# A change to a kernel

A Trainium2 kernel in Tile. Each change is traced through the code before it is run; then its result is given, and at the end why.

## The inputs

From the reference program:

~~~python
D_MODEL = 2048
BATCH = 1
SEQ = 256
DEPTH = 1
DEC_BATCH = 8
DEC_SEQ = 4
PAST_LEN = 2048
PAGE_SIZE = 128
MIX_WIDTH = D_MODEL
GLA_WIDTH = MIX_WIDTH // 2
HGRN_WIDTH = MIX_WIDTH - GLA_WIDTH
GLA_HEADS = 4
GLA_DK = GLA_WIDTH // 2 // GLA_HEADS
GLA_DV = GLA_WIDTH // GLA_HEADS
GLA_RANK = 16
GLA_TAU = 16.0
HGRN_EXPAND = 128
HGRN_HEADS = HGRN_WIDTH // HGRN_EXPAND
HGRN_DI = HGRN_WIDTH // HGRN_HEADS
D_FF = ((8 * D_MODEL // 3 + 255) // 256) * 256
CHUNK = 64
EPS = 1e-6
IN_SIZES = (GLA_HEADS * GLA_DK,
            GLA_HEADS * GLA_DK,
            GLA_WIDTH,
            GLA_RANK,
            GLA_WIDTH,
            HGRN_HEADS * HGRN_EXPAND,
            HGRN_HEADS * HGRN_EXPAND,
            HGRN_WIDTH,
            HGRN_WIDTH)
IN_WIDTH = sum(IN_SIZES)
kernel_name = "hymba_gla_hgrn2_macaron_step"
_drawn_inputs = setup_inputs
def setup_inputs(seed: int = 0) -> dict:
    key = jax.random.key(seed)
    ks = jax.random.split(key, 16)
    f32 = jnp.float32
    def nrm(k, shape, scale):
        return jax.random.normal(k, shape, f32) * scale
    return {
        "x_prompt": nrm(ks[0], (BATCH, SEQ, D_MODEL), 1.0),
        "x_sample": nrm(ks[1], (DEC_BATCH, DEC_SEQ, D_MODEL), 1.0),
        "state_gla": nrm(ks[2], (DEPTH, DEC_BATCH, GLA_HEADS, GLA_DK, GLA_DV), 1.0),
        "state_hgrn": nrm(ks[3], (DEPTH, DEC_BATCH, HGRN_HEADS, HGRN_EXPAND, HGRN_DI), 1.0),
        "norm_gains": 1.0 + nrm(ks[4], (DEPTH, 6, D_MODEL), 0.02),
        "ffn1_w_in": nrm(ks[5], (DEPTH, D_MODEL, 2 * D_FF), D_MODEL ** -0.5),
        "ffn1_w_out": nrm(ks[6], (DEPTH, D_FF, D_MODEL), D_FF ** -0.5),
        "ffn2_w_in": nrm(ks[7], (DEPTH, D_MODEL, 2 * D_FF), D_MODEL ** -0.5),
        "ffn2_w_out": nrm(ks[8], (DEPTH, D_FF, D_MODEL), D_FF ** -0.5),
        "mix_w_in": nrm(ks[9], (DEPTH, D_MODEL, IN_WIDTH), D_MODEL ** -0.5),
        "gla_w_gate_up": nrm(ks[10], (DEPTH, GLA_RANK, GLA_HEADS * GLA_DK), GLA_RANK ** -0.5),
        "gla_b_gate": nrm(ks[11], (DEPTH, GLA_HEADS * GLA_DK), 0.01),
        "gla_norm": 1.0 + nrm(ks[12], (DEPTH, GLA_DV), 0.02),
        "hgrn_gamma": nrm(ks[13], (DEPTH, HGRN_HEADS * HGRN_EXPAND), 0.1),
        "hgrn_norm": 1.0 + nrm(ks[14], (DEPTH, HGRN_DI), 0.02),
        "mix_w_out": nrm(ks[15], (DEPTH, MIX_WIDTH, D_MODEL), MIX_WIDTH ** -0.5),
    }
def setup_inputs(seed=0):
    import zlib
    import numpy as np
    out = dict(_drawn_inputs(seed))
    spreads = {}
    factors = {'gla_b_gate': 8.0, 'gla_norm': 5.893, 'hgrn_norm': 5.808}
    for name, (base, spread) in spreads.items():
        noise = np.random.default_rng([zlib.crc32(name.encode()), seed]).standard_normal(out[name].shape)
        drawn = base * np.exp(spread * noise) if base else spread * noise
        out[name] = __import__('jax').numpy.asarray(drawn.astype(out[name].dtype))
    for name, factor in factors.items():
        out[name] = (out[name] * factor).astype(out[name].dtype)
    return out
~~~

## The kernel

This version passes the check below. Parts that the changes do not touch are left out, as marked.

~~~python
import math
from contextlib import ExitStack
import concourse.bass as bass
import concourse.tile as tile
from concourse import mybir
from concourse.masks import make_identity
from concourse._compat import with_exitstack
F32 = mybir.dt.float32
F32R = mybir.dt.float32r
U8 = mybir.dt.uint8
AF = mybir.ActivationFunctionType
ALU = mybir.AluOpType
PSUM = bass.MemoryType.PSUM
P = 128
TP = 256
TS = 32
T = TP + TS
# ... lines 18 to 20 left out
KT = D // P
# ... lines 22 to 26 left out
QSCALE = 128.0 ** -0.5
# ... lines 28 to 32 left out
class Weights:
# ... lines 34 to 39 left out
        self.behind = None
# ... lines 41 to 62 left out
    def fill(self):
# ... lines 64 to 66 left out
        for _ in self.pieces(1):
            pass
    def pieces(self, n):
# ... lines 70 to 77 left out
        for j in range(n):
# ... lines 79 to 82 left out
            i2 = self.nc.vector.tensor_tensor(l[:, a, c], raw[:, a, c], h[:, a, c].bitcast(F32), op=ALU.subtract).ins
# ... lines 84 to 86 left out
        more = self.split in self.extra_units
        held = sum((i in self.extra_units) == more for i in range(self.used, self.split))
        return held < (2 if more else HL_BUFS)
    def ahead(self, most=99):
        if self.behind is not None:
            ins, self.behind = self.behind, None
            with self.tc.issue_after(ins):
                self.ahead(most)
            return
        self.fill()
        while self.split < len(self.srcs) and self.room() and most:
            self.part()
            self.fill()
            most -= 1
# ... lines 101 to 107 left out
def trunk_kernel(ctx, tc, x_prompt, x_sample, state_gla, state_hgrn, norm_gains, f1_in, f1_out, f2_in, f2_out,
# ... lines 109 to 111 left out
    V, S, G, PE = nc.vector, nc.scalar, nc.gpsimd, nc.tensor
    const = ctx.enter_context(tc.tile_pool(name="const", bufs=1))
    xpool = ctx.enter_context(tc.tile_pool(name="xpool", bufs=1))
    rawp = ctx.enter_context(tc.tile_pool(name="rawp", bufs=RAW_BUFS))
    hlp = ctx.enter_context(tc.tile_pool(name="hlp", bufs=HL_BUFS))
# ... lines 117 to 132 left out
    def act(out, in_, func, **kw):
        act_set(func)
        ins = S.activation(out, in_, func, **kw).ins
        order(ins, cur["load"])
        cur["users"].append(ins)
        return ins
    def mmtile(name):
        return mmp.tile([P, 512], F32, name=name, tag="mm")
    def auxtile(name):
        return aux.tile([P, 512], F32, name=name, tag="aux")
    W = Weights(tc, rawp, hlp)
    def block_units(w, col, k0, nk, width=512):
        per = 1024 // width
# ... lines 146 to 173 left out
    for kind, g in HORDER:
        if kind == "hi":
# ... lines 176 to 182 left out
    ffn2_start = len(W.srcs)
# ... lines 184 to 186 left out
    onesD = const.tile([P, P], F32, name="onesD")
    G.memset(onesD, 1.0 / D)
# ... lines 189 to 191 left out
    gate = const.tile([P, 3], F32, name="gate")
# ... lines 193 to 196 left out
    FIRST = 2
# ... lines 198 to 200 left out
    EARLY = 4
    x = [xpool.tile([P, T], F32, name=f"x{k}") for k in range(KT)]
    yg = [xpool.tile([P, 4, T], F32, name=f"y{k}") for k in range(4)]
    y = [yg[k // 4][:, k % 4, :] for k in range(KT)]
    xh = [xpool.tile([P, T], F32R, name=f"xh{k}") for k in range(KT)]
    xl = [xpool.tile([P, T], F32R, name=f"xl{k}") for k in range(KT)]
    rt = xpool.tile([P, T], F32, name="rt")
# ... lines 208 to 212 left out
    def split_to(parts, src, col):
        i1 = S.activation(parts[0], src, AF.Copy, scale=col).ins
        i2 = V.scalar_tensor_tensor(parts[1], src, col, parts[0].bitcast(F32), op0=ALU.mult, op1=ALU.subtract).ins
# ... lines 216 to 219 left out
    ldp = first.enter_context(tc.tile_pool(name="ld", bufs=6, side="right"))
    stage = ldp.tile([96, P], F32, name="stage", bufs=1)
    stage2 = ldp.tile([P, P], F32, name="stage2", bufs=1)
# ... lines 223 to 229 left out
    def load_x(j):
        c = slice(j * TP, (j + 1) * TP)
        xin = ldp.tile([P, 2, TP], F32, name=f"xin{j}", tag="xin")
        nc.sync.dma_start(xin, x_prompt[0, :, c].rearrange("(t p) c -> p t c", p=P))
        xins.append(xin)
    xs = ldp.tile([P, TURNED[0] * P], F32, name="xs", bufs=1)
# ... lines 236 to 240 left out
    W.load_row(0)
    W.load_row(1)
    load_x(1)
    load_s(TP, 3 * TP)
    W.load_row(0)
    W.load_row(1)
    load_x(2)
    W.load()
    load_x(3)
    load_s(3 * TP, TURNED[0] * P)
    load_x(4)
    def warm(n):
        ps = auxtile("warm")
        for _ in range(n):
            PE.matmul(ps[:, 0:P], onesD, onesD, start=True, stop=True)
    warm(7)
    tp = auxtile("tp_prm")
    PE.transpose(tp[:, 0:96], stage, ident[0:96, 0:96])
    V.tensor_copy(prm[:, 0:96], tp[:, 0:96])
    def x_tile(k):
        if k in TURNED:
            ins = split_x(0, k)
            if k + 3 in TURNED:
                with tc.issue_after(ins[1]):
# ... lines 265 to 268 left out
        tp = auxtile(f"tp_x{k}")
        for t in range(2):
            PE.transpose(tp[:, t * P:(t + 1) * P], xin[:, t, c], ident)
        PE.transpose(tp[:, TP:TP + P], xs[:, k * P:(k + 1) * P], ident)
        ins = split_to((xh[k], xl[k]), tp[:, 0:T], gain(0, k))
# ... lines 274 to 281 left out
        with tc.issue_after(ins[0]), tc.issue_after(ins[1]):
            copy()
        if k + 3 in TURNED:
            with tc.issue_after(ins[1]):
# ... lines 286 to 289 left out
    xb = ldp.tile([P, len(TURNED), T // TS, TS], F32, name="xb", bufs=1)
# ... lines 291 to 301 left out
    def x_first(k):
        with tc.issue_after(product[0]) if k >= FIRST else ExitStack():
            ins = x_tile(k)
        if k < 4:
            if k % 2 == 0:
                unit.append(W.pieces(2 if k else 4))
            for _ in range(2 if k < FIRST else 1):
                with tc.issue_after(ins[0]), tc.issue_after(ins[1]):
                    ins = next(unit[-1])
            if copies:
                with tc.issue_after(ins[0]), tc.issue_after(ins[1]):
                    copies.pop()()
        if k % 2 == 1:
            if k >= 3:
                with tc.issue_after(ins[0]), tc.issue_after(ins[1]):
                    W.ahead(1)
            W.fill()
            if k == 5:
                with tc.issue_after(G.tensor_copy(xb[:, 0, 0, 0:1], x[4][:, 0:1]).ins):
                    load_blocks()
            if k // 2 + 5 < TURNED[0] // 2:
                with tc.issue_after(W.last[W.loaded - 1]):
# ... lines 324 to 326 left out
        ins = x_first(k)
    warm(3)
    with tc.issue_after(ins[1]):
        V.tensor_scalar(hg1[:, 0:KT], prm[:, 16:32], 0.5, None, op0=ALU.mult)
        V.tensor_scalar(hg1[:, KT:], prm[:, 80:96], 0.5, None, op0=ALU.mult)
        V.tensor_copy(onesR, onesD)
    def prm2():
        tp = auxtile("tp_prm2")
        PE.transpose(tp[:, 0:P], stage2, ident)
# ... lines 336 to 338 left out
        V.tensor_tensor(lb, gam, gam, op=ALU.max)
        V.tensor_tensor(lb, gam, lb, op=ALU.subtract)
        act(lb, lb, AF.Exp)
        V.reciprocal(omlb, lb)
        V.tensor_tensor(omlb, lb, omlb, op=ALU.mult)
        V.tensor_tensor(lb, omlb, omlb, op=ALU.subtract)
# ... lines 345 to 366 left out
        ps = auxtile(name)
# ... lines 368 to 376 left out
        V.tensor_tensor(l, src, h.bitcast(F32), op=ALU.subtract)
        return h, l
    def rstd(dst, parts, name, tmps=None):
# ... lines 380 to 387 left out
        act(r, r, AF.Exp, scale=-0.5)
        S.activation(t, r, AF.Square, scale=0.5 ** 0.5)
        S.activation(n, r, AF.Copy, scale=-1.0)
        V.scalar_tensor_tensor(t, ms[:, 0:T], EPS, t, op0=ALU.add, op1=ALU.mult)
        return V.scalar_tensor_tensor(dst, t, -1.5, n, op0=ALU.add, op1=ALU.mult).ins
    class PreNorm:
        def __init__(self, name, update, ahead, at):
            self.name, self.update, self.ahead, self.at, self.late = name, update, ahead, at, []
            self.tmps = None
        def tick0(self, k):
            for j in range(k + self.ahead, min(KT, k + self.ahead + 1)):
                self.split = self.update(j)
        def tick1(self, k):
            if k < 8:
                with tc.issue_after(self.split[0]), tc.issue_after(self.split[1]):
                    for j in (2 * k, 2 * k + 1):
                        sq_add(x[j], j)
                    if k == 7:
                        self.parts = high_low(acc)
            if k == self.at:
                ins = rstd(rt, self.parts, self.name, self.tmps and self.tmps())
                behind = [G.memset(gate[:, 0:1], 0.0).ins, V.tensor_copy(gate[:, 1:2], epst).ins,
                          S.activation(gate[:, 2:3], epst, AF.Copy).ins]
                self.behind = behind
                with ExitStack() as es:
                    for i in behind:
                        order(i, ins)
                        es.enter_context(tc.issue_after(i))
                    for f in self.late:
                        f()
    class Fill:
        def __init__(self, pool, name, gains, gnext, some, ahead):
            self.gnext, self.name, self.some, self.ahead = gnext, name, some, ahead
# ... lines 421 to 430 left out
        def products(self, mm, ps):
            self.ps = auxtile(self.name)
            n = 0
            for dst, parts in ((ps, self.tiles[0]), (self.ps[:, 0:T], self.tiles[1])):
                for k in range(EARLY):
                    for ready in mm(dst, k, parts[k], dst is not ps and k == EARLY - 1):
                        with ExitStack() as es:
                            if n >= self.some:
                                es.enter_context(tc.issue_after(self.mean if n < self.some + 5 else self.row))
                            ins = ready().ins
                        if n < self.ahead:
# ... lines 442 to 445 left out
        def scaled(self):
            self.sum = sqp.tile([P, T], F32, name="fsum", tag="pn")
            S.activation(self.sum, self.ps[:, 0:T], AF.Copy)
            V.tensor_tensor(self.sum, self.sum, self.scale[:, 0:T], op=ALU.mult)
        def total(self, ps):
            V.tensor_tensor(self.sum, self.sum, ps, op=ALU.add)
            return self.sum
    def post_norm(gcol, gnext, lasts, name, fill):
        parts = [[sq[:, c:c + P] for c in (0, P, T - P)] for sq in (acc, *(sq for sq, _ in lasts))]
        rc, inss = mean_cols(auxtile(name), parts, 0, 3, True)
        fill.old_mean, fill.mean = inss[0], inss[-1]
        if name != "postm":
            with tc.issue_after(lasts[-1][1]):
                W.ahead(1)
        def update(k):
            V.tensor_tensor(y[k], y[k], fill.scale[:, 0:T], op=ALU.mult)
            ins = V.scalar_tensor_tensor(x[k], y[k], gcol(k), x[k], op0=ALU.mult, op1=ALU.add).ins
            return *split_x(gnext, k), ins
        def go():
            fill.scale, fill.row = spread(rc, name + "s")
            for k in range(UPDATED):
                with ExitStack() as es:
                    if k == 1:
                        es.enter_context(tc.issue_after(ins[2]))
                    ins = update(k)
                if k == AHEAD:
                    W.behind = ins[0]
        fill.go = go
        return update
    product = [None]
    def block(name, nk, rhs, evac, width=512, tick=None, tail=1, hold=False, most=99, fill=None, late=0, byk=()):
        nf, per = width // P, 1024 // width
        nu = nk // per
        ps = [mmtile(f"{name}_{f}") for f in range(nf)]
        ws = [W.next() for _ in range(EARLY // per)] if fill else []
        def mm3(dst, w, f, k, parts, start, stop):
            a, c = k % per, slice(f * P, f * P + P)
            yield lambda: PE.matmul(dst, w[0][:, a, c], parts[0], start=start, stop=False)
            yield lambda: PE.matmul(dst, w[0][:, a, c], parts[1], start=False, stop=False)
            yield lambda: PE.matmul(dst, w[1][:, a, c], parts[0], start=False, stop=stop)
        def mm(w, f, k):
            if not fill or f or k >= EARLY:
                for ready in mm3(ps[f][:, 0:T], w, f, k, rhs(k), k == 0, k == nk - 1):
                    product[0] = ready().ins
        if fill:
            fill.products(lambda dst, k, parts, stop: mm3(dst, ws[k // per], 0, k, parts, k == 0, stop), ps[0][:, 0:T])
        for u in range(nu - tail):
            w = ws.pop(0) if ws else W.next()
            if u not in byk:
                for f in range(nf):
                    for k in range(u * per, (u + 1) * per):
                        mm(w, f, k)
                    if tick is not None and f % 2:
                        tick(u * per + f // 2)
            for k in range(u * per, (u + 1) * per) if u in byk else ():
                if fill and k < UPDATED:
                    fs = range(1 if k < EARLY else 0, nf)
                    threes = [list(mm3(ps[f][:, 0:T], w, f, k, rhs(k), k == 0, False)) for f in fs]
# ... lines 504 to 506 left out
                    with tc.issue_after(product[0]):
                        for three in threes:
                            product[0] = three[1]().ins
                elif k < late:
                    threes = [list(mm3(ps[f][:, 0:T], w, f, k, rhs(k), k == 0, False)) for f in range(nf)]
                    for ready in [r for t in threes for r in t[:2]] + [t[2] for t in threes]:
                        product[0] = ready().ins
                else:
                    for f in range(nf):
                        mm(w, f, k)
                if tick is not None:
                    tick(k)
            W.ahead(most)
            if fill and u == 5:
                fill.scaled()
        ws = [W.next() for _ in range(tail)]
        ks = range((nu - tail) * per, nk)
        ticked = 0
        for f in range(nf):
            for k in ks:
                mm(ws[k // per - (nu - tail)], f, k)
            evac(f, fill.total(ps[f][:, 0:T]) if fill and f == 0 else ps[f][:, 0:T])
            while tick is not None and (ticked + 1) * nf <= (f + 1) * len(ks):
                tick(ks[ticked])
                ticked += 1
        if not hold:
            W.ahead()
    def xrhs(k):
        return xh[k], xl[k]
    def ffn(tag, gcol, gnext, pn, before, fill=None):
        final = gnext is None
        border = []
        with ExitStack() as pools:
            fp = pools.enter_context(tc.tile_pool(name=f"ffn{tag}", bufs=2))
            hid, final_tiles = {}, []
            def do_in(c):
                hh = fp.tile([P, 4, T], F32R, name=f"hh{tag}_{c}", tag="hh")
                hl = fp.tile([P, 4, T], F32R, name=f"hl{tag}_{c}", tag="hl")
                hid[c] = (hh, hl)
                gs = []
                def gate(g):
                    def run():
                        V.tensor_tensor(g, g, rt, op=ALU.mult)
                        act(g, g, AF.Silu)
                    return run
                def ev_gate(f, ps):
                    g = fp.tile([P, T], F32, name="g", tag="g", bufs=6)
                    gs.append(g)
                    if c == 0:
                        W.behind = S.activation(g, ps, AF.Copy).ins
                        pn.late.append(gate(g))
                    else:
                        V.tensor_tensor(g, ps, rt, op=ALU.mult)
                        act(g, g, AF.Silu)
                def ev_up(f, ps):
                    u = fp.tile([P, T], F32, name="u", tag="u", bufs=3)
                    V.tensor_tensor(u, ps, rt, op=ALU.mult)
                    V.tensor_tensor(u, u, gs[f], op=ALU.mult)
                    S.activation(hh[:, f, :], u, AF.Copy)
                    V.tensor_tensor(hl[:, f, :], u, hh[:, f, :].bitcast(F32), op=ALU.subtract)
                if c == 0:
                    block(f"gate{tag}_0", KT, xrhs, ev_gate, tick=pn.tick0, most=1 if final else 0, fill=fill,
                          late=0 if final else FIRST, byk=range(KT))
                    before.close()
                    if not final:
                        border.append(Border(mixer_start, hg1, gnext, 5, 2))
                else:
                    block(f"gate{tag}_{c}", KT, xrhs, ev_gate, byk={1: (2,), 2: (0,)}.get(c, ()))
                if final and c == 0:
                    last_pool()
                block(f"up{tag}_{c}", KT, xrhs, ev_up, tick=pn.tick1 if c == 0 else None,
                      byk=(0,) if c < 3 else ())
            lasts, zs, blocks = [], [], []
            def last_pool():
                zp = pools.enter_context(tc.tile_pool(name="last", bufs=1, side="right", reuse_waits="tile"))
                for n in ("z", "x"):
                    final_tiles.append((zp.tile([P, KT, 2, P], F32, name=f"{n}T"), zp.tile([P, D // 4], F32, name=f"{n}S")))
                final_tiles.append(zp)
            def blocks32():
# ... lines 586 to 594 left out
            def move32(g, dst, dsts, queues):
                b32, bs32 = blocks[-1]
                n = 0
                for b in range(4):
                    rows, cols = slice(b * TS, (b + 1) * TS), slice(b * TS, (b + 1) * TS)
                    for q in range(4):
                        queues[n % len(queues)].dma_start(
                            dst[q * TS:(q + 1) * TS, 4 * g:4 * g + 4, :, cols].rearrange("p k t c -> p (k t) c"),
# ... lines 603 to 606 left out
            def by_token(src, k, dst, dsts):
                tp = auxtile("tp_f")
                for t in range(2):
                    PE.transpose(tp[:, t * P:(t + 1) * P], src[:, t * P:(t + 1) * P], ident)
                S.activation(dst[:, k], tp[:, 0:TP].rearrange("p (t c) -> p t c", c=P), AF.Copy)
            def samples(zss, dsts):
                tp = auxtile("tp_s")
                for f, z in enumerate(zss):
                    PE.transpose(tp[0:TS, f * P:(f + 1) * P], z[:, TP:T], ident)
                S.activation(dsts[3 * TS:P, :], tp[0:TS, :], AF.Copy)
            def do_out(c, n):
                hs = [hid.pop(c + i) for i in range(n)]
                if final:
                    zt, xt = final_tiles[0:2]
                end = c + n == NCH
                if end:
                    act_set(AF.Sqrt)
                    if not final:
                        border[0].fill.old()
                for o in range(4):
                    def ev(f, ps):
# ... lines 628 to 630 left out
                        elif final and end and k == KT - 1:
                            sq = sqp.tile([P, T], F32, name="sq", tag="sq")
                            with ExitStack() as es:
                                for r in (slice(0, P), slice(P, T)):
                                    V.tensor_tensor(y[k][:, r], ps[:, r], y[k][:, r], op=ALU.add)
                                    ins = V.tensor_tensor(sq[:, r], y[k][:, r], y[k][:, r], op=ALU.mult).ins
                                    es.enter_context(tc.issue_after(ins))
# ... lines 638 to 640 left out
                        if end and not (final and k == KT - 1):
# ... lines 642 to 644 left out
                        if end:
                            if not final:
                                border[0].fill.new(k)
                            elif k < KT - 1:
                                z = fp.tile([P, T], F32, name="z", tag="z", bufs=4)
                                S.activation(z, y[k], AF.Copy, scale=gcol(k))
# ... lines 651 to 658 left out
                    block(f"out{tag}_{c}_{o}", 4 * n, lambda k: [t[:, k % 4, :] for t in hs[k // 4]], ev,
                          tail=2 if end and o == 3 else 1, hold=end and o == 3)
# ... lines 661 to 683 left out
    def finish(last, rest, zt, xt):
# ... lines 685 to 687 left out
        def total(cols, t, start, stop):
            return PE.matmul(mss[t % 2][:, t:t + 1], cols, onesD[:, 0:1], start=start, stop=stop, skip_group_check=True).ins
        def scale(t):
# ... lines 691 to 705 left out
        behind = scale(2)
# ... lines 707 to 722 left out
    def mixer(pn, border):
        with ExitStack() as mx:
            gp = mx.enter_context(tc.tile_pool(name="gp", bufs=2))
            cst = mx.enter_context(tc.tile_pool(name="cst", bufs=1))
            tmp = mx.enter_context(tc.tile_pool(name="tmp", bufs=2))
            pn.tmps = lambda: [tmp.tile([P, T], F32, name=f"rs{t}", tag=t, bufs=1 if t == "z" else 2) for t in ("z", "lsg", "ls")]
            sp = []
            def scan_pool():
                border.pools.close()
                sp.append(mx.enter_context(tc.tile_pool(name="scan", bufs=2, side="right", reuse_waits="tile")))
                its.append(sp[0].tile([P, 256], F32, name="it", bufs=1))
                spares.append(sp[0].tile([P, 4, T], F32, name="vx", bufs=1))
# ... lines 735 to 744 left out
            its, vs32, qm, spares = [], [], [], []
# ... lines 746 to 753 left out
            araw = tmp.tile([P, KT, 16], F32, name="araw", tag="ls")
            with tc.issue_after(pre1.behind[2]):
                S.dma_start(araw, mi[:, 2048:2064].rearrange("(k p) c -> p k c", p=P))
            G.memset(ahl[:, 512:].bitcast(F32), 0.0)
            def scale_lr():
                with tc.issue_after(pn.split[0]), tc.issue_after(pn.split[1]):
                    V.tensor_tensor(ag, araw, prm[:, 2 * KT:3 * KT].unsqueeze(2).broadcast_to([P, KT, 16]), op=ALU.mult)
            def setup():
                mi32 = sp[0].tile([P, 576], mybir.dt.int32, name="mi32", tag="Q", bufs=1)
                bm32 = tmp.tile([96, NB], mybir.dt.int32, name="bm32", tag="qs")
# ... lines 764 to 775 left out
                some = tmp.tile([P, 1], mybir.dt.int32, name="some", tag="v3", bufs=4)
                V.tensor_reduce(some, mi32[:, 128:192], axis=mybir.AxisListType.X, op=ALU.max)
                G.tensor_tensor(far, mi32[:, 192:256], some.broadcast_to([P, 64]), op=ALU.mult)
# ... lines 779 to 793 left out
                for dv in (256, 128):
                    S.activation(ones[dv], onesD, AF.Copy, scale=float(D // dv))
            pn.late.append(setup)
# ... lines 797 to 799 left out
            def group_tiles(nm):
                return {n: gp.tile([P, 2, T], F32, name=f"{n}_{nm}", tag=n) for n in ("q", "k", "f")}
            def vtiles(nm):
                vs32.append(vs32.pop(0))
                return (gp.tile([P, 4, 2, P], F32, name=f"V{nm}", tag="V"), vs32[-1],
                        gp.tile([96, 512], F32R, name=f"Vs{nm}", tag="Vs"))
            turns = []
            def ev_v(Vt, V32, Vs, g, spare):
                vg = yg[g]
                flat = spare.rearrange("p f c -> p (f c)")
                b32 = flat[:, 0:4 * TP].rearrange("p (q n c) -> p q n c", q=4, c=TS)
                bs32 = flat[:, 4 * TP:].rearrange("p (f c) -> p f c", c=TS)
                def turn32(f):
                    def run():
                        for i in (f, f + 1):
                            V.transpose(b32[:, :, 2 * i:2 * i + 2, :], vg[:, i, 0:TP].rearrange("p (t q c) -> p q t c", t=2, q=4))
                        if f:
                            V.transpose(bs32, vg[:, :, TP:T])
                    return run
                def move32(b, sample):
                    rows = cols = slice(b * TS, (b + 1) * TS)
                    def run():
                        if sample:
                            for n in range(4):
                                r = slice(n * TS, (n + 1) * TS)
                                G.dma_start(V32[0:TS].rearrange("p (f c) -> p f c", c=P)[:, :, r], bs32[r])
                        for q in range(4):
                            G.dma_start(Vt[q * TS:(q + 1) * TS, :, :, cols].rearrange("p f t c -> p (f t) c"), b32[rows, q])
                    return run
                def ev(f, ps):
                    V.tensor_tensor(vg[:, f, :], ps, rt, op=ALU.mult)
                    if f == 3:
                        turns.append(turn32(0))
                        turns.append(turn32(2))
                        turns.extend(move32(b, b == 0) for b in range(4))
                return ev
            def log_sigmoid(out, z):
                e = tmp.tile([P, T], F32, name="ls", tag="ls")
                S.activation(e, z, AF.Abs)
                act(e, e, AF.Exp, scale=-1.0)
                act(e, e, AF.Ln, bias=1.0)
                V.scalar_tensor_tensor(out, z, 0.0, e, op0=ALU.min, op1=ALU.subtract)
            def scan(d, Vt, V32, Vs, gla, ytile0, s0, sp_out, ss_out):
# ... lines 843 to 847 left out
                fs, c = [d["f"]], 0
                F = sp[0].tile([P, 2, 278], F32, name="F", tag="F", bufs=1)
                for n in (144, 72, 32, 16, 8, 4, 2):
                    fs.append(F[:, :, c:c + n])
# ... lines 852 to 855 left out
                def load_state():
                    if loads:
                        a, b0 = loads.pop(0)
                        t = sp[0].tile([P, nb, dv], F32, name="s0", tag="s0", bufs=8)
                        with tc.issue_after(W.last[W.loaded - 3]):
# ... lines 861 to 865 left out
                def lay(lv, src):
                    h = 1 << lv
                    W.behind = S.activation(R[:, :, lv, :].rearrange("p a (n k) -> p a n k", k=h), halves(src, h, True),
                                            AF.Copy).ins
                def quarters(ps, queries):
                    for j in range(4):
                        i, a = j // 2, j % 2
                        for b in range(4):
                            t, q = i * P + b * TS, queries(i, a, b)
                            n = q.shape[-1] * (q.shape[-2] if len(q.shape) > 2 else 1)
                            PE.matmul(ps[b * TS:(b + 1) * TS, j * n:(j + 1) * n], k[:, a, t:t + TS], q,
                                      start=j == 0, stop=True, skip_group_check=True)
                def put_masked(src, h, m):
                    dst = Db.rearrange("p j (n two k) -> p j n two k", two=2, k=h)[:, :, :, 1, :]
                    mv = mk[:, m, :].rearrange("p (n k) -> p n k", k=h)
                    V.copy_predicated(dst, mv.unsqueeze(1).broadcast_to(dst.shape),
# ... lines 882 to 886 left out
                def score01():
                    ps = auxtile("sc01")
                    quarters(ps, lambda i, a, b: R[:, a, :, i * 64 + b * 16:i * 64 + (b + 1) * 16])
                    v = ps[:, P:P + 64].rearrange("p (i a c) -> p i a c", i=2, a=2)
                    for a in range(2):
                        for b in range(4):
                            PE.matmul(v[b * TS:(b + 1) * TS, :, a, :], one32,
                                      own[:, a, 0:P].rearrange("p (i c) -> p i c", i=2)[:, :, b * 16:(b + 1) * 16],
                                      start=False, stop=True, skip_group_check=True)
                    for a in range(2):
                        c = 192 + a * 16
                        PE.matmul(ps[0:TS, c:c + 16], one32, own[:, a, P:P + 16],
                                  start=False, stop=True, skip_group_check=True)
                        c = 224 + a * TS
                        PE.matmul(ps[0:TS, c:c + TS], k[:, a, TP:T], R[:, a, :, P:P + TS // 2],
                                  start=False, stop=True, skip_group_check=True)
                    return ps
                def put01(ps):
                    for lv in range(2):
                        put_masked(ps[:, 0:P].rearrange("p (j l c) -> p j l c", j=4, l=2)[:, :, lv], 1 << lv, lv)
                    dst = Db.rearrange("p j (n two) -> p j n two", two=2)[:, :, :, 0]
                    V.copy_predicated(dst, mk[:, 7, :].unsqueeze(1).broadcast_to(dst.shape),
                                      ps[:, P:P + 64].rearrange("p (j c) -> p j c", j=4))
                def put01_sample(ps):
                    dst = Ds[0:TS].rearrange("p a (n two) -> p a n two", two=2)[:, :, :, 0]
                    V.copy_predicated(dst, mk[0:TS, 7, :].unsqueeze(1).broadcast_to(dst.shape),
                                      ps[0:TS, 192:224].rearrange("p (a c) -> p a c", a=2))
                    for lv in range(2):
                        h = 1 << lv
                        dst = Ds[0:TS].rearrange("p a (n two k) -> p a n two k", two=2, k=h)[:, :, :, 1, :]
# ... lines 917 to 1107 left out
                def final(hs):
# ... lines 1109 to 1134 left out
                def inter_b():
                    for i in range(2):
                        c0 = TP + i * TS
                        PE.matmul(pos[0][1][:, c0:c0 + TS], its[0][:, i * P:(i + 1) * P], sel, start=False, stop=True,
                                  skip_group_check=True)
# ... lines 1140 to 1152 left out
                def norm_b(a):
                    mss[a] = auxtile("hms")
                    for j in range(2):
                        PE.matmul(mss[a][:, 0:T], ones[dv], sqs[a][j], start=j == 0, stop=j == 1)
                def norm_c(a):
                    r0 = tmp.tile([P, T], F32, name="r0", tag="lsg")
                    r1 = tmp.tile([P, T], F32, name="r1", tag="ls")
                    act(r0, mss[a][:, 0:T], AF.Ln, bias=epst)
                    act(r0, r0, AF.Exp, scale=-0.5)
# ... lines 1162 to 1177 left out
                for hs in heads:
# ... lines 1179 to 1192 left out
                    final(hs)
# ... lines 1194 to 1203 left out
            def tick(k=None):
# ... lines 1205 to 1221 left out
            def written(i):
                while gens and gens[0][0] <= i or later and i == 9:
                    tick()
            def ev_gla(d, first):
                def ev(f, ps):
                    dst = d["q"][:, f, :] if f < 2 else d["k"][:, f - 2, :]
                    scale = QSCALE if f < 2 else 1.0
                    if first:
                        S.activation(dst, ps, AF.Copy)
                        pn.late.append(lambda: V.scalar_tensor_tensor(dst, dst, scale, rt, op0=ALU.mult, op1=ALU.mult))
                    else:
                        V.scalar_tensor_tensor(dst, ps, scale, rt, op0=ALU.mult, op1=ALU.mult)
                return ev
            def a_lr():
                ps = mmtile("a_lr")
                for k in range(KT):
                    q = k % 4 * TS
                    PE.matmul(ps[q:q + 16, 0:T], ag[:, k, :], x[k], start=k < 4, stop=k >= KT - 4)
                G.memset(alr32[0:32, :], 0.0)
                S.activation(alr32[0:16, :], ps[0:16, 0:T], AF.Copy)
                for q in range(TS, P, TS):
                    V.tensor_tensor(alr32[0:16, :], alr32[0:16, :], ps[q:q + 16, 0:T], op=ALU.add)
            def lr_parts():
                V.tensor_tensor(alr32[0:16, :], alr32[0:16, :], rt[0:16, :], op=ALU.mult)
                S.activation(alr[0:32, :], alr32[0:32, :], AF.Copy)
                V.tensor_tensor(alr[32:64, :], alr32[0:32, :], alr[0:32, :].bitcast(F32), op=ALU.subtract)
                S.activation(alr[64:96, :], alr32[0:32, :], AF.Copy)
                for g in range(2):
                    c = slice(256 * g, 256 * g + 256)
                    S.activation(aw[:, c], aw32[g][0:96, 0:256], AF.Copy)
                    V.tensor_tensor(aw[64:96, c], aw32[g][64:96, 0:256], aw[64:96, c].bitcast(F32), op=ALU.subtract)
            def gla_decay(d, g, fs=(0, 1)):
                for f in fs:
                    a = 2 * g + f
                    zp = auxtile("zp")
                    PE.matmul(zp[:, 0:T], aw[:, a * P:(a + 1) * P], alr, start=True, stop=True)
                    z = tmp.tile([P, T], F32, name="z", tag="z", bufs=1)
                    V.tensor_scalar(z, zp[:, 0:T], prm[:, 96 + a:97 + a], None, op0=ALU.add)
                    log_sigmoid(z, z)
                    act(d["f"][:, f, :], z, AF.Exp, scale=1.0 / 16.0)
            def ev_hgrn(d, g):
                chains = []
                def chain(f, z):
                    ls = tmp.tile([P, T], F32, name="lsg", tag="lsg")
                    log_sigmoid(ls, z)
                    if f >= 2:
                        act(ls, ls, AF.Exp)
                        V.scalar_tensor_tensor(z, z, QSCALE, ls, op0=ALU.mult, op1=ALU.mult)
                        return
                    hd = 2 * g + f
                    V.tensor_tensor(z, ls, z, op=ALU.subtract)
                    act(z, z, AF.Exp)
                    act(ls, ls, AF.Exp)
                    V.tensor_scalar(z, z, omlb[:, hd:hd + 1], None, op0=ALU.mult)
                    V.tensor_scalar(d["f"][:, f, :], ls, omlb[:, hd:hd + 1], lb[:, hd:hd + 1], op0=ALU.mult, op1=ALU.add)
                def ev(f, ps):
                    z = d["q"][:, f - 2, :] if f >= 2 else d["k"][:, f, :]
                    ins = V.tensor_tensor(z, ps, rt, op=ALU.mult).ins
                    chains.append((f, z))
                    if f >= 2:
                        with tc.issue_after(ins):
                            for _ in range(f - 1):
                                chain(*chains.pop(0))
                    if f == 3:
                        chain(*chains.pop(0))
                return ev
            for g in range(2):
                d = group_tiles(f"g{g}")
                block(f"qk{g}", KT, xrhs, ev_gla(d, g == 0), tick=tick if g else pn.tick0, most=99 if g else 1,
                      fill=None if g else border.fill, byk=() if g else range(KT))
                if g == 0:
                    scan_pool()
                if g == 0:
                    vt = vtiles("g0")
                    block("v0", KT, xrhs, ev_v(*vt, 2, yg[1]),
                          tick=lambda k: (pn.tick1(k), scale_lr() if k == 8 else a_lr() if k == 10 else lr_parts() if k == 12 else None), byk=(2,))
                    with tc.issue_after(W.recent[0]), tc.issue_after(W.recent[1]):
                        lower_bounds()
                    turns.insert(0, lambda d=d: gla_decay(d, 0))
                else:
                    turns.extend([lambda d=d, f=f: gla_decay(d, 1, (f,)) for f in range(2)])
                    vt = vtiles("g1")
                    block("v1", KT, xrhs, ev_v(*vt, 2, yg[1]), tick=tick)
                gens.append((g, scan(d, *vt, True, 4 * g, state_gla[0][:, 2 * g:2 * g + 2],
                                     sgp[0, 0, 2 * g:2 * g + 2], sgs[0][:, 2 * g:2 * g + 2]), True))
            ds, vts = {}, {}
            for kind, g in HORDER:
                if kind == "hi":
                    written(g)
                    vts[g] = vtiles(f"h{g}")
                    block(f"hi{g}", KT, xrhs, ev_v(*vts[g], 2 + g, spares[0] if g else yg[3]), tick=tick, byk=(0,))
                else:
                    written(g)
                    ds[g] = group_tiles(f"h{g}")
                    block(f"hfq{g}", KT, xrhs, ev_hgrn(ds[g], g), tick=tick, byk=(0,) if g == 2 else ())
                for j in list(ds):
                    if j // 2 in vts:
                        c = slice((j % 2) * 256, (j % 2 + 1) * 256)
                        vt, v32, vs = vts[j // 2]
                        gens.append((2 + j, scan(ds.pop(j), vt[:, (j % 2) * 2:(j % 2 + 1) * 2], v32[:, c], vs[:, c], False, 8 + 2 * j,
                                                 state_hgrn[0][:, 2 * j:2 * j + 2], shp[0, 0, 2 * j:2 * j + 2],
                                                 shs[0][:, 2 * j:2 * j + 2]), kind == "hfq"))
            def ev_gate(n):
                held = []
                def ev(f, ps):
                    t = 4 * n + f
                    z = spares[0][:, f, :]
                    ins = V.tensor_tensor(z, ps, rt, op=ALU.mult).ins
                    if n >= 2:
                        act(z, z, AF.Silu)
                        held.append((y[t], z))
                        if f == 3:
                            W.behind = ins
                        for yt, g in held[:-1] if f < 3 else held:
                            V.tensor_tensor(yt, yt, g, op=ALU.mult)
                        del held[:-1]
                        return
                    s = tmp.tile([P, T], F32, name="lsg", tag="lsg")
                    log_sigmoid(s, z)
                    act(s, s, AF.Exp)
                    V.tensor_tensor(y[t], y[t], z, op=ALU.mult)
                    V.tensor_tensor(y[t], y[t], s, op=ALU.mult)
                return ev
# ... lines 1345 to 1347 left out
            def tick_silu(k):
                if k == 13:
                    written(9)
                    act_set(AF.Silu)
                else:
                    tick(k)
            def tick_last(k):
                if 2 <= k < 14:
                    split_y(k - 2)
            for n in range(4):
                block(f"gate{n}", KT, xrhs, ev_gate(n), tick=(tick, tick, tick_silu, tick_last)[n], byk=((), (0,), (5,), (0,))[n])
            for t in range(12, KT):
                split_y(t)
            act_set(AF.Sqrt)
        lasts = []
        border = Border(ffn2_start, prm[:, 3 * KT:], 4, 1)
        border.fill.old()
        for o in range(4):
            def ev(f, ps):
# ... lines 1367 to 1369 left out
                ins = S.activation(y[k], ps, AF.Copy).ins
                if k < KT - 1:
                    _, i2 = sq_add(y[k], k, 0, KT - 2, KT - 1)
                if k == KT - 2:
                    with tc.issue_after(ins), tc.issue_after(i2):
                        W.ahead(1)
                border.fill.new(k)
            block(f"mo{o}", KT, xrhs, ev, byk=() if o else (0,), tail=2 if o == 3 else 1, hold=o == 3)
        return post_norm(lambda k: gain(3, k), 4, lasts, "postm", border.fill), border
    class Border:
        def __init__(self, n, gains, gnext, some, ahead=0):
            self.pools = ExitStack()
            top = self.pools.enter_context(tc.tile_pool(name=f"top{gnext}", bufs=1, side="right"))
            top.tile([P, 56], F32, name=f"gap{gnext}")
            W.begin_extra(self.pools.enter_context(tc.tile_pool(name=f"hx{gnext}", bufs=2, side="right")), wider(n))
            self.fill = Fill(self.pools.enter_context(tc.tile_pool(name=f"fl{gnext}", bufs=1, side="right")),
                             f"fill{gnext}", gains, gnext, some, ahead)
    pn = pre1 = PreNorm("pre1", x_first, FIRST, 11)
    pn.late.append(prm2)
    u, border = ffn(1, lambda k: hg1[:, k:k + 1], 2, pn, first)
    u, border = mixer(PreNorm("pre2", u, UPDATED, 11), border)
    ffn(2, lambda k: hg1[:, KT + k:KT + k + 1], None, PreNorm("pre3", u, UPDATED, 11), border.pools, border.fill)
# ... lines 1392 to 1405 left out
def kernel(**inputs):
# ... lines 1407 to 1413 left out
    for name in _INS + ["masks"]:
        a = _masks() if name == "masks" else _np.ascontiguousarray(inputs[name])
        arrays[f"in_{name}_dram"] = a
        args.append(nc.dram_tensor(f"in_{name}_dram", a.shape, _mybir.dt.from_np(a.dtype), kind="ExternalInput").ap())
    for i, shape in enumerate(_OUTS):
        args.append(nc.dram_tensor(f"out_{i}_dram", shape, _mybir.dt.float32, kind="ExternalOutput").ap())
# ... lines 1420 to 1423 left out
~~~

## The check

Each version is built for the chip and then run in the instruction-level simulator with its race detector on. The run must end, and the outputs must be finite and agree with the reference within bounds. A version can fail by a data race, a semaphore race, a deadlock, NaN or inf, wrong values, a read of memory that it has not written, or a refusal by the build. The simulator fills memory that was never written with NaN and refuses most reads of bytes that still belong to an earlier tile. Tile gives a tile its slot at its first write; tiles of one tag take their slots in the order in which the code first writes them, while other ready work may be reordered; a deadlock over slots is found when the kernel is built. The race detector takes semaphore waits and drains, with what follows from them, as order. Queue order serves between TensorE's matmuls and transposes, except in the row-tile case below; on another engine it does not order a compute instruction's write after an earlier compute instruction's read, whatever the distance. It also counts as data races, when nothing orders them, two engines on one PSUM bank and 32-partition quadrant, reads included; two matmuls from different row tiles of one tiling mode into one bank and quadrant; and two Pool instructions in which different Q7 cores both read or both write the same 16 partitions, the cores being counted from each operand's start partition. A wait on an engine's compute instruction covers its earlier compute instructions. Most reads of SBUF or PSUM bytes last written under another tensor's name are refused, padding included.

## Change 1, to the kernel above

~~~diff
--- before.py
+++ after.py
@@ -253,7 +253,21 @@
         ps = auxtile("warm")
         for _ in range(n):
             PE.matmul(ps[:, 0:P], onesD, onesD, start=True, stop=True)
-    warm(7)
+    wide = ldp.tile([P, 512], F32R, name="wide", bufs=1)
+    V.tensor_copy(wide.rearrange("p (a c) -> p a c", c=P), onesD.unsqueeze(1).broadcast_to([P, 4, P]))
+    def warm_wide(n):
+        ps = auxtile("warm")
+        for i in range(n):
+            PE.matmul(ps, wide[:, i % 2 * P:(i % 2 + 1) * P], wide, start=True, stop=True)
+    def warm_quarters(n):
+        ps = auxtile("warm")
+        for _ in range(n):
+            for q in range(0, P, TS):
+                PE.matmul(ps, wide[q:q + TS, 0:P], wide[q:q + TS, :], start=True, stop=True, skip_group_check=True)
+    warm(2)
+    warm_wide(4)
+    warm_quarters(3)
+    warm_wide(2)
     tp = auxtile("tp_prm")
     PE.transpose(tp[:, 0:96], stage, ident[0:96, 0:96])
     V.tensor_copy(prm[:, 0:96], tp[:, 0:96])
~~~

### Trace

1. The diff has one hunk, which replaces `warm(7)`.
- `wide`: a new SBUF tile [128, 512] of float32r in pool `ldp`, bufs=1, 2 KiB per partition.
- `V.tensor_copy(wide..., onesD...broadcast_to([P, 4, P]))`: VectorE writes all of `wide` and reads `onesD`.
- `warm_wide(n)`: one PSUM tile of tag "aux", [128, 512] fp32, and n matmuls with K=128, M=128, N=512.
- `warm_quarters(n)`: one "aux" tile and 4n matmuls with K=32, M=128, N=512, operands starting at partitions 0, 32, 64, 96, all writing the whole of `ps`.
- Calls: `warm(2)`, `warm_wide(4)`, `warm_quarters(3)`, `warm_wide(2)`. Four "aux" tiles are taken where one was taken before.

2. Removed: five of the seven `onesD` matmuls. Nothing reads a "warm" tile, so no reader loses its producer. The `onesD` read behind `G.memset(onesD, 1.0 / D)` remains in `warm(2)`, so TensorE still waits on that memset first.

3. Who writes `wide` before its first read? The rearrange gives [128, 4, 128], and the source is `onesD` [128, 128] repeated 4 times with step 0. All 512 columns on all 128 partitions are written under the name `wide`. `onesD` is written earlier in the code by the GpSimd memset, and the read is an ordinary tile dependency. The matmuls read `wide` after this copy, a cross-engine read-after-write on one tile, which Tile orders by a semaphore. No unwritten byte reaches TensorE.

4. Legality of the copy. Both operands are in SBUF and start at partition 0, and there is one tensor input. VectorE writing float32r occurs in `split_to`, where `parts[1]` is an `xl` tile of F32R. Element size is 4 bytes on both sides and the shapes agree, so no printed operand breaks a rule. The next VectorE instruction in the code is the later `V.tensor_copy(prm[:, 0:96], tp[:, 0:96])`, which touches neither `wide` nor `onesD` as output; the two share no operand.

5. Space. `ldp` grows by 512 × 4 = 2048 bytes per partition. The pool sizes of `rawp` and `hlp` depend on lines left out, so the total cannot be formed. A refusal for lack of space is possible but is not shown by the printed lines.

6. `warm_wide(4)` by hand.
- i=0: lhsT `wide[:, 0:128]`, rhs `wide` [128, 512].
- i=1: lhsT `wide[:, 128:256]`.
- i=2: columns 0:128 again; i=3: columns 128:256.
Each output is 128 partitions × 512 fp32 = 2 KiB, exactly one bank, which is the limit for one matmul. Both operands are float32r. Each matmul has start=True and stop=True, so each is its own group and overwrites. All use the full array in one row position, and the check accepts queue order between such TensorE instructions. Each output element is 128 × (1/2048)², which is finite. `warm_wide(2)` is the same with i=0 and 1.

7. Slots of tag "aux". The tiles are first written in code order: warm, wide, quarters, wide, then `tp_prm`. Each warm tile has only TensorE writers and is released when its last matmul is done. Its inputs are `onesD` and `wide`, and the copy into `wide` depends only on the memset and on a bufs=1 slot of its own. Could a slot cycle form? A later "aux" tile waits only for an earlier one whose matmuls need nothing later. The `aux` pool's bufs is in lines left out, but the chain is linear for any count. No cycle exists.

8. `warm_quarters(3)` by hand, first trip.
- q=0: lhsT `wide[0:32, 0:128]`, rhs `wide[0:32, :]`, output `ps` partitions 0–127, columns 0–511.
- q=32: operands on partitions 32–63, the same output.
- q=64: partitions 64–95, the same output.
- q=96: partitions 96–127, the same output.
Trips 2 and 3 repeat this, 12 matmuls in all, ending with q=96. The Trainium skill, "TensorE: Matmul & The Clock Gate", states that the row tile position follows the partition where lhsT and rhs start in SBUF, at 0, 32, 64 or 96, and that K=32 matmuls in distinct row groups run concurrently, starting about 4 ns apart. So the four matmuls sit in row tiles (0,0), (32,0), (64,0) and (96,0) of one tiling mode, 32 rows × 128 columns. Both operands of each start on the same partition and that start is a legal position, so the shapes give no ground for refusal.

9. Are the q=0 and q=32 matmuls ordered? Both write the one bank of `ps`, in all four quadrants, at the same bytes. They are neighbours on TensorE, with no instruction of another engine between them in the dataflow. The same page says matmuls complete in program order, but that does not keep them from overlapping in time. The Trainium skill, "PSUM — Partial Sum Buffer", states that different row tiles may not use one PSUM bank at the same time, that software has to synchronise them, and that two such writes into one bank and quadrant were measured to raise the collision error at four or more fp32 columns. Here each writes 512. The loop holds no wait or drain. Tile gives two TensorE instructions queue order only, and the check says queue order does not serve across row tiles. `skip_group_check=True` by its name concerns the accumulation group check and adds no wait. The pair q=0, q=32 of the first trip is an unordered conflict, as are the pairs after it.

10. Does the passing code contradict this? In `quarters`, the operand `k[:, a, t:t + TS]` spans all 128 partitions and the output is `ps[b * TS:(b + 1) * TS, ...]`. In `a_lr`, `ag[:, k, :]` spans all partitions and the output is `ps[q:q + 16, 0:T]`. Both are column tiles in separate quadrants, which may share a bank. The new loop is the opposite case: operands sliced by partition and output unsliced. Those lines do not close the finding. That `ps` is never read does not close it either, since the check counts the two writes themselves.

11. Remaining places. `tp_prm` and the later `warm(3)` only take their "aux" slots later in the rotation; their writers and readers are unchanged. No output value depends on the new code. `wide` stays in `ldp` until `before.close()`, long after its last read.

12. Weighing. A lack of SBUF space from the extra 2 KiB, or a builder objection to float32r with 32 rows, would be met at build time, but neither follows from the printed lines. The conflict in `warm_quarters` is certain on every schedule: matmuls from row tiles 0 and 32 write one bank and quadrant with only queue order between them. The forecast is a data race, a PSUM bank conflict at the second matmul of `warm_quarters`.

Verdict before the run: it fails with a data race (chance of passing: 7 in 100).

### Result

The version failed with a data race.

~~~text
PsumBankConflict: PSUM bank conflict (core 0): PE WRITE(warm_196) and the earlier PE WRITE(warm_196) both use PSUM bank 6, partitions 0-31, and nothing orders them: the earlier instruction is PE instruction #7 and engine PE is only synchronized with PE instructions through #0. PSUM collision: two Tensor Engine matmuls from different row tiles (stationary operands at SBUF partitions 0 and 32, tiling mode 32x128) write the same PSUM bank quadrant (partitions 0-127 and 0-127) without ordering. The PE array runs different row tiles of one tiling mode concurrently; on trn2 this is NRT error 1004 (PSUM_COLLISION) at 4 or more fp32 columns per matmul and silently wrong sums at 1-2 columns.
Prior Instruction I-197 :  PE Matmult out=[dt.float32@warm_196_set:[[512, 128], [1, 512]]] in=[dt.float32r@wide_186_set:[[512, 32], [1, 512]], dt.float32r@wide_186_set:[[512, 32], [1, 128]]] start_tensor_calc=True stop_tensor_calc=True tile_size=(32, 128) tile_position=(0, 0) 
Current Instruction I-198 :  PE Matmult out=[dt.float32@warm_196_set:[[512, 128], [1, 512]]] in=[dt.float32r@wide_186_set+16384:[[512, 32], [1, 512]], dt.float32r@wide_186_set+16384:[[512, 32], [1, 128]]] start_tensor_calc=True stop_tensor_calc=True tile_size=(32, 128) tile_position=(32, 0) 
~~~

## Trying a fix

Step 9 found this fault. I-197 reads `wide` at partition 0, tile_position (0, 0); I-198 is the q=32 matmul, its +16384 being 32 rows of 512 and its position (32, 0). Both write warm_196 in bank 6. Each row tile needs its own bank.

~~~diff
--- before.py
+++ after.py
@@ -261,8 +261,8 @@
             PE.matmul(ps, wide[:, i % 2 * P:(i % 2 + 1) * P], wide, start=True, stop=True)
     def warm_quarters(n):
-        ps = auxtile("warm")
+        pss = [mmtile(f"warm{q}") for q in range(4)]
         for _ in range(n):
             for q in range(0, P, TS):
-                PE.matmul(ps, wide[q:q + TS, 0:P], wide[q:q + TS, :], start=True, stop=True, skip_group_check=True)
+                PE.matmul(pss[q // TS], wide[q:q + TS, 0:P], wide[q:q + TS, :], start=True, stop=True, skip_group_check=True)
     warm(2)
     warm_wide(4)
~~~

Four live "mm" tiles give four banks, one per row tile. The first `block` with `byk=range(KT)` already interleaves four "mm" tiles, so the pool holds at least four. Repeats in one bank keep one row tile, and later matmuls there use another tiling mode, where queue order serves. That `mmp` is open this early is only likely, its line being left out. The build already fitted `wide`, and no new SBUF is taken, so a pass is expected. Chance of passing: 88 in 100.

The patched version passed the check.

The run confirms the bank per row tile, that `mmp` is open there, which the forecast guessed from a left-out line, and that the "mm" pool holds the four live tiles; the patched version was not run on a chip. The patch cures the fault and keeps all twelve matmuls, giving up only the single shared output tile. "Each row tile needs its own bank" is too strong: the check counts bank and quadrant, and a wait would order the writes too.

## Why change 1 failed

The rule is in the Trainium skill, "PSUM — Partial Sum Buffer": different row tiles may not write one bank and quadrant at the same time unless software orders them. The passing `warm` also overwrites one bank repeatedly, but its operands span all 128 partitions, so every matmul has the same row position and queue order serves.

A chip would meet the fault too (not run): the page gives error 1004 at 4 or more fp32 columns per matmul, and these write 512, even though the data is unused.

The trace in hindsight. Step 9 decided it, resting on the row positions worked out in step 8; both hold. Step 5 met left-out lines (the pool sizes) and left its question open, step 7 argued for any bufs of `aux`, step 10 rested on the unprinted binding of `k` in `scan`, and step 9 read `skip_group_check=True` from its name. The runs settle the doubts of steps 5, 7, 9 and 12: the build found room for the 2048 bytes of `wide`, accepted float32r operands on 32 rows and found no slot cycle, and the flag added no order between the two matmuls. The patched version, which keeps `wide` and all its matmuls, also ran to the end.

To carry over. When a change slices matmul operands by partition (starts 0, 32, 64, 96), check where each such matmul writes: where different row tiles of one tiling mode would write one PSUM bank and 32-partition quadrant, give them different banks, or put a wait between them. This holds for warm-up matmuls whose output is never read.
